# A change to a kernel

A Trainium2 kernel in raw Bass. Each change is traced through the code before it is run; then its result is given, and at the end why.

## The inputs

From the reference program:

~~~python
D_MODEL = 1024
BATCH = 1
SEQ = 1024
DEPTH = 1
DEC_BATCH = 1
DEC_SEQ = 64
PAST_LEN = 512
CHUNK = 64
EPS = 1e-6
SSD_HEADS = 8
SSD_HEAD_DIM = 64
SSD_INNER = SSD_HEADS * SSD_HEAD_DIM
SSD_GROUPS = 2
SSD_STATE = 64
CONV_W = 4
CONV_CH = SSD_INNER + 2 * SSD_GROUPS * SSD_STATE
FOX_HEADS = 4
FOX_HEAD_DIM = 64
FOX_INNER = FOX_HEADS * FOX_HEAD_DIM
FOX_BLOCK = 128
MLP_GROUPS = 4
MLP_GROUP_DIM = 64
MLP_INNER = MLP_GROUPS * MLP_GROUP_DIM
MLP_CHUNK = 128
D_MIX = SSD_INNER + FOX_INNER + MLP_INNER
PROJ_SIZES = (SSD_INNER, CONV_CH, SSD_HEADS, FOX_INNER, FOX_INNER, FOX_INNER, FOX_HEADS, MLP_INNER, MLP_INNER)
D_PROJ = SSD_INNER + CONV_CH + SSD_HEADS + 3 * FOX_INNER + FOX_HEADS + 2 * MLP_INNER
PEER_HEADS = 8
PEER_KEYS = 128
PEER_EXPERTS = PEER_KEYS * PEER_KEYS
PEER_D_KEY = 256
PEER_TOPK = 16
PEER_BLOCK = 256
kernel_name = "hymba_ssd_fox_chunkmlp_peer_stream_step"
~~~

The reference program's inputs, by name, type and shape:

~~~text
x_prompt: float32 [1, 1024, 1024]
x_sample: float32 [1, 64, 1024]
c_prompt: float32 [1, 1024]
c_sample: float32 [1, 1024]
cache_fox_k: float32 [1, 1, 512, 4, 64]
cache_fox_v: float32 [1, 1, 512, 4, 64]
cache_fox_logf: float32 [1, 1, 512, 4]
state_ssm: float32 [1, 1, 8, 64, 64]
state_conv: float32 [1, 1, 3, 768]
norm1_g: float32 [1, 1024]
norm2_g: float32 [1, 1024]
w_ada: float32 [1, 1024, 6144]
b_ada: float32 [1, 6144]
w_in: float32 [1, 1024, 2572]
conv_w: float32 [1, 4, 768]
conv_b: float32 [1, 768]
dt_bias: float32 [1, 8]
a_log: float32 [1, 8]
d_skip: float32 [1, 8]
ssd_norm_g: float32 [1, 512]
q_norm_g: float32 [1, 64]
k_norm_g: float32 [1, 64]
fgate_b: float32 [1, 4]
w_s: float32 [1, 4, 128, 128]
b_s: float32 [1, 4, 128]
w_out: float32 [1, 1024, 1024]
peer_wq: float32 [1, 1024, 2048]
peer_keys: float32 [1, 8, 2, 128, 128]
peer_u: float32 [1, 16384, 1024]
peer_v: float32 [1, 16384, 1024]
~~~

## The kernel

This version passes the check below. Parts that the changes do not touch are left out, as marked.

~~~python
from contextlib import ExitStack
import concourse.bass as bass
from concourse import mybir
F32 = mybir.dt.float32
U32 = mybir.dt.uint32
ALU = mybir.AluOpType
ACT = mybir.ActivationFunctionType
X = mybir.AxisListType.X
P = 128
DM = 1024
KD = DM // P
SEQ, TS, PAST = 1024, 64, 512
NT = SEQ // P
NPAST = PAST // P
EPS = 1e-6
H, HD, G, NS = 8, 64, 2, 64
SI = H * HD
NB = 6
FH, FD = 4, 64
CB = 6 * KD
GONE = -1e30
AUG = 97
PH, PK, TK = 8, 128, 16
NSLOT = PH * TK
RING = 8
BATCH = 2
C_XBC, C_Z, C_QK, C_UM, C_VFD = 0, 768, 1280, 1792, 2304
DPROJ = 2572
N_VFD = 268
S_BIAS, S_SIGN, S_ALOG, S_DSKIP, S_GSSD, S_GQ, S_GK, S_BS = 0, 12, 24, 32, 40, 552, 616, 680
class Chain:
    def __init__(self, eng, sem):
        self.eng, self.sem, self.base, self.n = eng, sem, 0, 0
    def __call__(self, ins):
        ins.then_inc(self.sem, 1)
        self.n += 1
        self.eng.wait_ge(self.sem, self.base + self.n)
    def loop(self, i, per, first):
        self.base, self.n = i * per + first, 0
class Steps:
    def __init__(self, eng, sem):
        self.eng, self.sem, self.n = eng, sem, 0
    def mark(self, ins):
        ins.then_inc(self.sem, 1)
        self.n += 1
    def after(self):
        self.eng.wait_ge(self.sem, self.n)
def prev(eng, sem, value):
    if not isinstance(value, int) or value > 0:
        eng.wait_ge(sem, value)
def build(nc, a, o):
    with ExitStack() as ctx:
        sems = {}
        def sb(name, shape, dt=F32):
            return ctx.enter_context(nc.sbuf_tensor(name, shape, dt))
        def sem(name):
            if name not in sems:
                sems[name] = ctx.enter_context(nc.semaphore(name))
            return sems[name]
        bank = [ctx.enter_context(nc.psum_tensor(f"bank{i}", [P, 512], F32)) for i in range(8)]
        xmid = nc.dram_tensor("xmid", [SEQ + P, DM], F32).ap()
        ident, ones, upto, after = (sb(n, [P, P]) for n in ("ident", "ones", "upto", "after"))
        maskq = sb("maskq", [P, P])
        small = sb("small", [P, 684])
        modc = sb("modc", [P, CB, 2])
        gain1, gain2 = sb("gain1", [P, KD, 2]), sb("gain2", [P, KD, 2])
        badac, n1c, n2c = sb("badac", [P, CB]), sb("n1c", [P, KD]), sb("n2c", [P, KD])
        sel = sb("sel", [P, 2])
        aneg = sb("aneg", [P, H])
        s_const, s_smallin, s_silc, s_mod, s_init = (sem(n) for n in ("consts", "small_in", "silu_c", "mod", "init"))
        dchain, achain, pchain = sem("dve_chain"), sem("act_chain"), sem("pool_chain")
        N_KEYS = 2 * PH * PK
        shared = sb("shared", [P, KD * DPROJ])
        wqT = shared[:, 0:2 * PH * DM].rearrange("p (a n) -> p a n", n=DM)
        keysT = shared[:, 2 * PH * DM:2 * PH * DM + N_KEYS]
        PA = ExitStack()
        def sa(name, shape, dt=F32):
            return PA.enter_context(nc.sbuf_tensor(name, shape, dt))
        with PA:
# ... lines 80 to 84 left out
            g1row = sa("g1row", [P, 2, DM])
            wsT, bsT = sa("wsT", [P, 4, P]), sa("bsT", [P, 4])
            cwc, cbc = sa("cwc", [P, NB, 4]), sa("cbc", [P, NB])
            xt = sa("xt", [P, DM])
            xn = sa("xn", [P, DM])
            hT = sa("hT", [P, KD, P])
            silc = hT[:, :, 0:32]
            xbc = sa("xbc", [P, NB, P + 3])
            xc = sa("xc", [P, NB, P])
            zs = sa("zs", [P, SI])
            um = sa("um", [P, 512])
            xtok = sa("xtok", [P, 640])
            sq = um
            mod_row = (xtok[:, 0:512], um[:, :])
            qa, ka = sa("qa", [P, FH, AUG]), sa("ka", [P, FH, AUG])
            kc, qT = sa("kc", [P, FH, P]), sa("qT", [P, FH, P])
            vt = sa("vt", [P, FH, FD + 1])
            E = sa("E", [P, H * P])
            cbm = sa("cbm", [P, G, P])
            xdt = sa("xdt", [P, SI])
# ... lines 105 to 125 left out
            FIRST = lambda n: isinstance(n, int) and n == 0
            T_OF = lambda n: TS if FIRST(n) else P
            HIST = lambda n: n - 1 if n else NPAST
            HB = lambda n: (HIST(n) + 3) // 4
            HIST_BEFORE = lambda n: sum(FH * HB(m) for m in range(n))
            KEYS_BEFORE = lambda n: sum(FH * (HB(m) + 1) for m in range(n))
            KEY_BANK = lambda n, h, c: 5 + h % 3 if HB(n) == 0 else 6 - c if HB(n) == 1 else 5 + (c + 1) % 3
            @block.sync
            def _(sp):
                sp.dma_start(xn[0:TS, :], a["x_sample"]).then_inc(sem("x_in"), 16)
                sp.wait_ge(sem("silc_clear"), 1)
                sp.dma_start(silc[:, :, 0:2], a["c"]).then_inc(sem("c_in"), 16)
                wv = a["w_ada"].rearrange("(k p) n -> p k n", p=P)
                def ada(c):
                    sp.dma_start(wada[:, c % 2], wv[:, :, 512 * c:512 * c + 512]).then_inc(sem(f"ada_in{c % 2}"), 16)
                ada(0)
                ada(1)
                for dst, src in ((badac[:, :], a["b_ada"]), (n1c[:, :], a["norm1"]), (n2c[:, :], a["norm2"]),
                                 (small[:, :], a["small"]), (wsT[:, :, :], a["w_s"]), (bsT[:, :], a["b_s"]), (cwc[:, :, :], a["conv_w"]),
                                 (cbc[:, :], a["conv_b"]), (pk[:, :, :], a["past_k"].rearrange("(j p) n -> p j n", p=P)),
                                 (plf[:, :, :], a["past_f"].rearrange("(j p) n -> p j n", p=P)), (xbc[:, :, 0:3], a["conv0"])):
                    sp.dma_start(dst, src).then_inc(s_smallin, 16)
                sp.wait_ge(sem("hist_clear"), 2)
                for j in range(NPAST):
                    sp.dma_start(vh[:, j, :, 0:FD], a["past_v"][j * P:(j + 1) * P, :].rearrange("p (h d) -> p h d", h=FH)).then_inc(s_smallin, 16)
                for g in range(G):
                    sp.dma_start(st[64 * g:64 * g + 64, 256 * g:256 * g + 256], a["ssm0"][64 * g:64 * g + 64, :]).then_inc(s_smallin, 16)
# ... lines 153 to 158 left out
                def stores(n, T, kd, vd, fdst, xrow, xsrc, xnext):
                    prev(sp, sem("xmid_ready"), n)
                    sp.dma_start(xt[0:T, :], xsrc).then_inc(sem("x_again"), 16)
                    if xnext is not None:
                        sp.wait_ge(sem("xT"), n + 1)
                        sp.dma_start(xn[:, :], xnext).then_inc(sem("x_in"), 16)
                    else:
                        sp.wait_ge(sem("um_mm"), n + 1)
                        sp.dma_start(keysT, a["keysT"].rearrange("p a b -> p (a b)")).then_inc(sem("keys_in"), 16)
                        sp.dma_start(wqT, a["wqT"]).then_inc(sem("wq_in"), 16)
                    sp.wait_ge(sem("k_norm"), n + 1)
                    sp.dma_start(kd.rearrange("p (h d) -> p h d", h=FH), ka[0:T, :, 0:FD]).then_inc(sem("k_stored"), 16)
                    sp.wait_ge(sem("v_copied"), n + 1)
                    sp.dma_start(vd.rearrange("p (h d) -> p h d", h=FH), vt[0:T, :, 0:FD]).then_inc(sem("v_stored"), 16)
                    sp.wait_ge(sem("lg"), n + 1)
                    sp.dma_start(fdst, lg[0:T, 0:FH]).then_inc(sem("f_stored"), 16)
                    sp.wait_ge(sem("xmid_ready"), n + 1)
                    sp.dma_start(xrow, mix[0:T, :]).then_inc(sem("xmid_stored"), 16)
                stores(0, TS, o["ks"], o["vs"], o["fs"], xmid[SEQ:SEQ + TS, :], a["x_sample"], a["x_prompt"][0:P, :])
                sp.wait_ge(sem("vn"), 1)
                sp.dma_start(o["mlpv"], vn[0:TS, :]).then_inc(sem("vn_stored"), 16)
                sp.wait_ge(sem("state"), 1)
                for g in range(G):
# ... lines 182 to 184 left out
                for t in range(NT):
                    rows = slice(t * P, t * P + P)
                    stores(t + 1, P, o["kp"][rows, :], o["vp"][rows, :], o["fp"][rows, :], xmid[rows, :], a["x_prompt"][rows, :], a["x_prompt"][t * P + P:t * P + 2 * P, :] if t < NT - 1 else None)
                sp.wait_ge(sem("state"), NT + 1)
                for g in range(G):
                    sp.dma_start(o["ssm_p"][64 * g:64 * g + 64, :], st[64 * g:64 * g + 64, 256 * g:256 * g + 256]).then_inc(sem("state_stored"), 16)
                sp.wait_ge(sem("conv_hist"), NT + 1)
                sp.dma_start(o["conv_p"], xbc[:, :, 0:3]).then_inc(sem("state_stored"), 16)
                for name, times in (("k_stored", NT + 1), ("v_stored", NT + 1), ("f_stored", NT + 1), ("xmid_stored", NT + 1),
                                    ("state_stored", 6), ("vn_stored", 1)):
                    sp.wait_ge(sem(name), 16 * times)
            @block.gpsimd
            def _(pool):
                pool.memset(silc[:, :, :], 0.0).then_inc(sem("silc_clear"), 1)
                for tile, value in ((ident, 0.0), (ones, 1.0), (upto, 1.0), (after, 1.0), (maskq, 0.0)):
                    pool.memset(tile[:, :], value).then_inc(pchain, 1)
                pool.wait_ge(pchain, 5)
                for tile, cmp, fill, step, chan in ((ident, ALU.not_equal, 1.0, -1, 1), (upto, ALU.is_ge, 0.0, 1, -1), (after, ALU.is_gt, 0.0, -1, 1),
                                                    (maskq, ALU.is_ge, GONE, -1, 1)):
                    last = pool.affine_select(out=tile[:, :], in_=tile[:, :], pattern=[[step, P]], compare_op=cmp, fill=fill, base=0, channel_multiplier=chan)
                last.then_inc(s_const, 1)
                pool.memset(vh[:, :, :, :], 0.0).then_inc(pchain, 1)
                pool.memset(st[:, :], 0.0).then_inc(sem("hist_clear"), 1)
                pool.wait_ge(pchain, 6)
                pool.memset(vh[:, :, :, FD:FD + 1], 1.0).then_inc(sem("hist_clear"), 1)
                pool.memset(ka[:, :, :], 0.0).then_inc(pchain, 1)
                pool.memset(qa[:, :, :], 0.0).then_inc(pchain, 1)
                pool.memset(vt[:, :, :], 1.0).then_inc(pchain, 1)
                pool.wait_ge(pchain, 9)
                pool.memset(ka[:, :, 96:97], 1.0).then_inc(pchain, 1)
                pool.memset(qa[:, :, 64:65], 1.0).then_inc(s_init, 1)
                pool.wait_ge(pchain, 10)
                pool.memset(segr[:, 0:8], 0.0).then_inc(s_init, 1)
            @block.tensor
            def _(pe):
                def mod_turned(c):
                    if c == 0:
                        pe.wait_ge(sem("sel"), 1)
                    pe.wait_ge(sem("mod_row"), c + 1)
                    for b in range(4):
                        mm = pe.matmul(bank[2][:, 2 * (4 * c + b):2 * (4 * c + b) + 2], mod_row[c % 2][:, b * P:(b + 1) * P], sel[:, :], start=True, stop=True)
                    mm.then_inc(sem("mod_turned"), 1)
                pe.wait_ge(s_silc, 1)
                for c in range(12):
                    pe.wait_ge(sem(f"ada_in{c % 2}"), 16 * (c // 2 + 1))
                    for k in range(KD):
                        j = slice(32 * (k % 4), 32 * (k % 4) + 32)
                        mm = pe.matmul(bank[c % 2][j, :], silc[:, k, :], wada[:, c % 2, k, :], start=(k < 4), stop=(k >= 4), tile_position=(0, 32 * (k % 4)))
                    mm.then_inc(sem("ada_used"), 1)
                    if c:
                        mod_turned(c - 1)
                mod_turned(11)
                def turn(out, src, w):
                    return pe.transpose(out, src, ident[0:w, 0:w])
                def x_turned(n):
                    T = T_OF(n)
                    pe.wait_ge(sem("xn"), n + 1)
                    prev(pe, sem("y_gated"), n)
                    for k in range(KD):
                        mm = turn(bank[k // 4][:, (k % 4) * P:(k % 4) * P + T], xn[0:T, k * P:(k + 1) * P], T)
                    mm.then_inc(sem("xT"), 1)
                x_turned(0)
                for i in range(2 * KD):
                    pe.wait_ge(sem("diag"), i + 1)
                    pe.matmul(bank[2 + i // 4][:, P * (i % 4):P * (i % 4) + P], ones[:, :], diag[:, i % 2, :], start=True, stop=True).then_inc(sem("gate_row"), 1)
                pe.wait_ge(sem("setup_read"), 1)
                for j in range(NPAST):
# ... lines 252 to 255 left out
                    pe.matmul(bank[5][:, 0:FH], upto[:, :], plf[:, j, :], start=True, stop=True)
                    pe.matmul(bank[5][:, 8:8 + FH], ones[:, :], plf[:, j, :], start=True, stop=True).then_inc(sem("past_sum"), 1)
                    pe.wait_ge(sem("past_sum_used"), j + 1)
                    if j:
# ... lines 260 to 263 left out
                def tile(n):
# ... lines 265 to 286 left out
                    pe.matmul(bank[7][0:T, 384:396], upto[0:T, 0:T], lg[0:T, :], start=True, stop=True)
                    pe.matmul(bank[7][:, 400:412], ones[0:T, :], lg[0:T, :], start=True, stop=True).then_inc(sem("sums"), 1)
                    pe.wait_ge(sem("seg_rhs"), n + 1)
                    pe.wait_ge(sem("z_silu"), n + 1)
# ... lines 291 to 317 left out
                    pe.wait_ge(sem("um_gelu"), n + 1)
# ... lines 319 to 331 left out
                    for h in range(H):
                        mm = pe.matmul(bank[0][0:T, h * HD:(h + 1) * HD], E[0:T, h * T:(h + 1) * T], xdt[0:T, h * HD:(h + 1) * HD], start=True, stop=True)
                    pe.matmul(bank[1][0:T, :], xc[:, 5, 0:T], st[:, :], start=True, stop=True).then_inc(sem("y_mm"), 1)
                    pe.matmul(bank[4][:, :], xtok[0:T, SI:SI + P], xde[0:T, :], start=True, stop=True).then_inc(sem("state_mm"), 1)
                    pe.wait_ge(sem("q_max"), n + 1)
                    for h in range(FH):
# ... lines 338 to 356 left out
                    def weigh(h):
                        pe.wait_ge(sem("pT_exp"), KEYS_BEFORE(n) + (HB(n) + 1) * (h + 1))
                        probs, own = ((pT, pT[:, 8, :]), (pT2, pown))[h % 2]
                        for j in range(HT):
                            pe.matmul(bank[2][0:T, h * 65:h * 65 + 65], probs[:, j, 0:T], vh[:, j, h, :], start=(j == 0), stop=False)
                        pe.matmul(bank[2][0:T, h * 65:h * 65 + 65], own[0:T, 0:T], vt[0:T, h, :], start=(HT == 0), stop=True).then_inc(sem("pv"), 1)
                    by_key(0)
                    for h in range(1, FH):
# ... lines 365 to 387 left out
                for n in range(NT + 1):
                    tile(n)
            @block.scalar
            def _(act):
                then = Chain(act, achain)
                act.wait_ge(sem("c_in"), 16)
                act.activation(silc[:, :, 0:2], silc[:, :, 0:2], ACT.Silu).then_inc(s_silc, 1)
                act.wait_ge(s_smallin, 16 * 17)
                act.activation(aneg[:, :], small[:, S_ALOG:S_ALOG + H], ACT.Exp).then_inc(sem("a_exp"), 1)
                def power(out, src, mean_of, done):
                    then(act.activation(out, src, ACT.Ln, scale=1.0 / mean_of, bias=EPS))
                    act.activation(out, out, ACT.Exp, scale=-0.5).then_inc(sem(done), 1)
                def x_gained(n):
                    T = T_OF(n)
                    act.wait_ge(sem("xT"), n + 1)
                    prev(act, sem("um_mm"), n)
                    ci = 1 if FIRST(n) else 0
                    if FIRST(n):
                        act.wait_ge(s_mod, 1)
                    for k in range(4, 8):
                        ins = act.activation(hT[:, k, 0:T], bank[1][:, (k - 4) * P:(k - 4) * P + T], ACT.Identity, scale=gain1[:, k, ci:ci + 1], bias=modc[:, k, ci:ci + 1])
                    ins.then_inc(sem("hT_act"), 1)
                act.wait_ge(sem("x_in"), 16)
                then(act.activation(E[0:TS, :], xn[0:TS, :], ACT.Square, accum_out=ssum[0:TS, :]))
                power(rstd[0:TS, :], ssum[0:TS, :], DM, "rstd")
                for c in range(12):
                    act.wait_ge(sem("ada_used"), c + 1)
                    if c >= 2:
                        act.wait_ge(sem("mod_turned"), c - 1)
                    act.activation(mod_row[c % 2], bank[c % 2][:, :], ACT.Copy).then_inc(sem("mod_row"), 1)
                x_gained(0)
                for j in range(NPAST):
                    act.wait_ge(sem("past_turned"), j + 1)
                    act.activation(kh[0:AUG, :, j * P:(j + 1) * P], bank[6][0:AUG, :].rearrange("p (h n) -> p h n", h=FH), ACT.Copy).then_inc(sem("past_kept"), 1)
                def tile(n):
                    T, HT, last = T_OF(n), HIST(n), n == NT
                    act.wait_ge(sem("xbc_mm"), n + 1)
                    prev(act, sem("conv_hist"), n)
                    act.activation(xbc[:, 0:4, 3:3 + T], bank[2][:, :].rearrange("p (b n) -> p b n", b=4)[:, :, 0:T], ACT.Copy)
                    act.activation(xbc[:, 4:6, 3:3 + T], bank[3][:, 0:256].rearrange("p (b n) -> p b n", b=2)[:, :, 0:T], ACT.Copy).then_inc(sem("xbc_copied"), 1)
                    act.wait_ge(sem("fd"), n + 1)
                    then(act.activation(fab[0:T, :], fd[0:T, :], ACT.Abs))
                    then(act.activation(fe[0:T, :], fab[0:T, :], ACT.Exp, scale=-1.0))
                    act.activation(fl[0:T, :], fe[0:T, :], ACT.Ln, bias=1.0).then_inc(sem("fd_ln"), 1)
                    act.wait_ge(sem("qk_mm"), n + 1)
                    prev(act, sem("mlp_out"), n)
                    act.activation(sq[0:T, :], bank[5][0:T, :], ACT.Square).then_inc(sem("qk_sq"), 1)
                    act.wait_ge(sem("qk_sum"), n + 1)
                    power(qr[0:T, :], qs[0:T, :], FD, "qk_rstd")
                    act.wait_ge(sem("z_mm"), n + 1)
                    prev(act, sem("y_gated"), n)
                    act.activation(zs[0:T, :], bank[4][0:T, :], ACT.Silu).then_inc(sem("z_silu"), 1)
                    act.wait_ge(sem("conv_sum"), n + 1)
                    act.activation(xc[:, :, 0:T], xc[:, :, 0:T], ACT.Silu).then_inc(sem("conv"), 1)
                    act.wait_ge(sem("um_mm"), n + 1)
                    prev(act, sem("mlp_out"), n)
                    act.activation(um[0:T, :], bank[6][0:T, :], ACT.Gelu_apprx_tanh).then_inc(sem("um_gelu"), 1)
                    act.wait_ge(sem("sums_used"), n + 1)
                    act.activation(expac[0:T, :], bank[7][0:T, 388:396], ACT.Exp)
                    act.activation(cdec[:, :], bank[7][:, 404:412], ACT.Exp).then_inc(sem("decays"), 1)
                    act.wait_ge(sem("seg"), n + 1)
                    prev(act, sem("pv"), n * 4)
                    for c in range(2 * T // P):
                        ins = act.activation(E[0:T, 512 * c:512 * c + 512], bank[4 + c][0:T, :], ACT.Exp)
                    ins.then_inc(sem("E"), 1)
                    act.wait_ge(sem("kT_mm"), n + 1)
                    act.activation(kc[0:AUG, :, 0:T], bank[2][0:AUG, :].rearrange("p (h n) -> p h n", h=FH)[:, :, 0:T], ACT.Copy).then_inc(sem("kT"), 1)
                    act.wait_ge(sem("qT_mm"), 2 * n + 1)
                    act.activation(qT[0:AUG, :, 0:T], bank[3][0:AUG, :].rearrange("p (h n) -> p h n", h=FH)[:, :, 0:T], ACT.Copy).then_inc(sem("qT"), 1)
                    act.wait_ge(sem("qT_mm"), 2 * n + 2)
                    act.activation(qT[0:AUG, :, 0:T], bank[3][0:AUG, :].rearrange("p (h n) -> p h n", h=FH)[:, :, 0:T], ACT.Copy).then_inc(sem("qT"), 1)
                    for h in range(FH):
                        for c in range(HB(n) + 1):
# ... lines 461 to 468 left out
                            if c < HB(n):
                                w = min(4, HT - 4 * c)
                                ins = act.activation((pT, pT2)[h % 2][:, 4 * c:4 * c + w, 0:T], bank[bk][:, :].rearrange("p (j n) -> p j n", j=4)[:, 0:w, 0:T], ACT.Exp)
                            else:
                                ins = act.activation((pT[0:T, 8, 0:T], pown[0:T, 0:T])[h % 2], bank[bk][0:T, 0:T], ACT.Exp)
                            ins.then_inc(sem("pT_exp"), 1)
                        if h == 2:
                            act.wait_ge(sem("v_var"), n + 1)
                            act.wait_ge(sem("y_gated"), n + 1)
                            then(act.activation(y2[0:T, :], y[0:T, :], ACT.Square, accum_out=ysum[0:T, :]))
                            norms = [(vr[0:T, :], var[0:T, :], 64, "v_rstd"), (yr[0:T, :], ysum[0:T, :], SI, "y_sq")]
                            if not last:
                                act.wait_ge(sem("x_in"), 16 * n + 32)
                                prev(act, sem("xmid_stored"), n * 16)
                                then(act.activation(mix[:, :], xn[:, :], ACT.Square, accum_out=ssum[:, :]))
                                norms.append((rstd[:, :], ssum[:, :], DM, "rstd"))
                            for out, src, mean_of, _ in norms:
                                then(act.activation(out, src, ACT.Ln, scale=1.0 / mean_of, bias=EPS))
                            for out, _, _, done in norms:
                                act.activation(out, out, ACT.Exp, scale=-0.5).then_inc(sem(done), 1)
                    if 0 < n < NT:
                        act.wait_ge(sem("pv"), n * 4 + 4)
                        act.activation(kh[0:AUG, :, (n - 1) * P:n * P], kc[0:AUG, :, :], ACT.Copy)
                        act.activation(vh[:, n - 1, :, :].rearrange("p h d -> p (h d)"), vt[:, :, :].rearrange("p h d -> p (h d)"), ACT.Copy).then_inc(sem("hist_kept"), 1)
                    else:
                        act.sem_inc(sem("hist_kept"), 1)
                    for half in range(2):
                        act.wait_ge(sem("mixT_mm"), 2 * n + half + 1)
                        act.activation(mixT[:, 4 * half:4 * half + 4, 0:T], bank[6 + half][:, :].rearrange("p (j n) -> p j n", j=4)[:, :, 0:T], ACT.Copy).then_inc(sem("mixT"), 1)
                    if not last:
                        x_gained(n + 1)
                for n in range(NT + 1):
                    tile(n)
            @block.vector
            def _(dve):
                then = Chain(dve, dchain)
                def bc(ap, shape):
                    return ap.broadcast_to(shape)
                dve.wait_ge(s_const, 1)
                then(dve.tensor_tensor(sel[:, :], ident[:, 0:2], ident[:, 32:34], ALU.add))
                then(dve.tensor_tensor(sel[:, :], sel[:, :], ident[:, 64:66], ALU.add))
                dve.tensor_tensor(sel[:, :], sel[:, :], ident[:, 96:98], ALU.add).then_inc(sem("sel"), 1)
                dve.wait_ge(s_smallin, 16 * 17)
                dve.wait_ge(sem("mod_turned"), 12)
                then(dve.tensor_tensor(modc[:, :, :], bank[2][:, 0:96].rearrange("p (b c) -> p b c", c=2), bc(badac[:, :].rearrange("p (b c) -> p b c", c=1), [P, CB, 2]), ALU.add))
                for gain, nrm, at in ((gain1, n1c, 8), (gain2, n2c, 32)):
                    then(dve.tensor_scalar(gain[:, :, :], modc[:, at:at + KD, :], 1.0, None, ALU.add))
                    then(dve.tensor_tensor(gain[:, :, :], gain[:, :, :], bc(nrm[:, :].rearrange("p (b c) -> p b c", c=1), [P, KD, 2]), ALU.mult))
                then(dve.memset(fcar[:, :], 0.0))
                dve.sem_inc(s_mod, 1)
                def x_scaled(n):
                    T = T_OF(n)
                    dve.wait_ge(sem("rstd"), n + 1)
                    dve.tensor_scalar(xn[0:T, :], xn[0:T, :], rstd[0:T, 0:1], None, ALU.mult).then_inc(sem("xn"), 1)
                def x_gained(n):
                    T = T_OF(n)
                    ci = 1 if FIRST(n) else 0
                    dve.wait_ge(sem("xT"), n + 1)
                    prev(dve, sem("um_mm"), n)
                    for k in range(4):
                        ins = dve.tensor_scalar(hT[:, k, 0:T], bank[0][:, k * P:k * P + T], gain1[:, k, ci:ci + 1], modc[:, k, ci:ci + 1], ALU.mult, ALU.add)
                    ins.then_inc(sem("hT_dve"), 1)
                x_scaled(0)
                x_gained(0)
                dve.wait_ge(s_const, 1)
                for i in range(2 * KD):
                    if i >= 2:
                        dve.wait_ge(sem("gate_row"), i - 1)
                    dve.tensor_scalar(diag[:, i % 2, :], ident[:, :], modc[:, 16 + i % KD, i // KD:i // KD + 1], None, ALU.mult).then_inc(sem("diag"), 1)
                dve.wait_ge(sem("gate_row"), 2 * KD)
                for i in range(4):
# ... lines 540 to 545 left out
                dve.wait_ge(s_init, 2)
                dve.wait_ge(s_mod, 1)
                for j in range(NPAST):
                    if j:
# ... lines 550 to 552 left out
                    then(dve.scalar_tensor_tensor(ka[:, :, 64], bank[5][:, 0:FH], -1.0, fcar[:, :], ALU.mult, ALU.subtract))
                    dve.tensor_tensor(fcar[:, :], fcar[:, :], bank[5][:, 8:8 + FH], ALU.add).then_inc(sem("past_sum_used"), 1)
                    dve.wait_ge(sem("past_sum_used"), j + 1)
                def tile(n):
# ... lines 557 to 576 left out
                    if not smp:
                        dve.wait_ge(sem("pv"), n * 4)
                        dve.wait_ge(sem("hist_kept"), n)
                    dve.tensor_copy(vt[0:T, :, 0:FD], bank[7][0:T, 0:256].rearrange("p (h d) -> p h d", h=FH)).then_inc(sem("v_copied"), 1)
                    dve.wait_ge(sem("fd_ln"), n + 1)
                    then(dve.scalar_tensor_tensor(dtc[0:T, :], fd[0:T, :], 0.0, fl[0:T, :], ALU.max, ALU.add))
                    prev(dve, sem("f_stored"), n * 16)
                    dve.tensor_scalar(lg[0:T, 0:FH], dtc[0:T, 0:FH], -1.0, None, ALU.mult)
                    dve.tensor_tensor(lg[0:T, FH:12], dtc[0:T, FH:12], aneg[0:T, :], ALU.mult).then_inc(sem("lg"), 1)
                    dve.wait_ge(sem("lg"), n + 1)
                    prev(dve, sem("out_mm"), n)
                    dve.tensor_tensor(segr[0:T, 0:H * T].rearrange("p (h n) -> p h n", h=H), bc(upto[0:T, 0:T].rearrange("p (h n) -> p h n", h=1), [T, H, T]),
                                      bc(lg[0:T, FH:12].rearrange("p (h n) -> p h n", n=1), [T, H, T]), ALU.mult).then_inc(sem("seg_rhs"), 1)
                    dve.wait_ge(sem("qk_sq"), n + 1)
                    dve.tensor_reduce(qs[0:T, :], sq[0:T, :].rearrange("p (h d) -> p h d", d=FD), X, ALU.add).then_inc(sem("qk_sum"), 1)
                    dve.wait_ge(sem("qk_rstd"), n + 1)
                    prev(dve, sem("k_stored"), n * 16)
                    for dst, at, gcol in ((qa, 0, S_GQ), (ka, 4, S_GK)):
# ... lines 595 to 604 left out
                    dve.wait_ge(sem("k_aug"), n + 1)
                    dve.tensor_tensor(fcar[:, :], fcar[:, :], bank[7][:, 400:404], ALU.add).then_inc(sem("sums_used"), 1)
                    dve.wait_ge(sem("xtok_mm"), n + 1)
                    prev(dve, sem("state_mm"), n)
# ... lines 609 to 616 left out
                    dve.wait_ge(sem("E"), n + 1)
# ... lines 618 to 636 left out
                    dve.wait_ge(sem("um_gelu"), n + 1)
# ... lines 638 to 645 left out
                    then(dve.tensor_tensor(vn[0:T, :], cen[0:T, :], cen[0:T, :], ALU.mult))
                    dve.tensor_reduce(var[0:T, :], g3(vn[0:T, :]), X, ALU.add).then_inc(sem("v_var"), 1)
                    dve.wait_ge(sem("y_mm"), n + 1)
                    dve.wait_ge(sem("decays"), n + 1)
# ... lines 650 to 659 left out
                    then(ins)
                    for g in range(G):
                        r, c = slice(64 * g, 64 * g + 64), slice(256 * g, 256 * g + 256)
                        ins = dve.tensor_tensor(st[r, c], st[r, c], bank[4][r, c], ALU.add)
                    ins.then_inc(sem("state"), 1)
                    prev(dve, sem("xmid_stored"), n * 16)
                    dve.wait_ge(sem("y_sq"), n + 1)
                    dve.scalar_tensor_tensor(mix[0:T, 0:SI], y[0:T, :], yr[0:T, 0:1], small[0:T, S_GSSD:S_GSSD + SI], ALU.mult, ALU.mult).then_inc(sem("mix_y"), 1)
                    dve.wait_ge(sem("v_rstd"), n + 1)
                    dve.tensor_tensor(g3(vn[0:T, :]), g3(cen[0:T, :]), gc(vr[0:T, :]), ALU.mult).then_inc(sem("vn"), 1)
                    if not last:
                        x_scaled(n + 1)
                    dve.wait_ge(sem("mlp_mm"), n + 1)
                    then(dve.tensor_tensor(g3(cen[0:T, :]), g3(bank[3][0:T, 0:256]), gc(bsT[0:T, :]), ALU.add))
                    dve.tensor_tensor(mix[0:T, 768:1024], cen[0:T, :], um[0:T, 0:256], ALU.mult).then_inc(sem("mlp_out"), 1)
                    dve.wait_ge(sem("pv"), n * 4 + 4)
                    o3 = bank[2][0:T, 0:260].rearrange("p (h d) -> p h d", h=FH)
                    then(dve.reciprocal(rden[0:T, :], o3[:, :, FD]))
                    dve.tensor_tensor(g3(mix[0:T, 512:768]), o3[:, :, 0:FD], gc(rden[0:T, :]), ALU.mult).then_inc(sem("fox_out"), 1)
                    if not last:
                        x_gained(n + 1)
# ... lines 681 to 684 left out
                    then(ins)
                    dve.tensor_tensor(mix[0:T, :], mix[0:T, :], xt[0:T, :], ALU.add).then_inc(sem("xmid_ready"), 1)
                tile(0)
                dve.wait_ge(sem("state_stored"), 48)
# ... lines 689 to 694 left out
        with ExitStack() as PB:
            def sp_(name, shape, dt=F32):
                return PB.enter_context(nc.sbuf_tensor(name, shape, dt))
# ... lines 698 to 720 left out
            TB = lambda n: P if n else TS
            SLOTS = lambda n: NSLOT if n else NSLOT // 2
            BEFORE = lambda n: n * NSLOT - NSLOT // 2 if n else 0
            heads = lambda n: PH if n else PH // 2
            flat = lambda ap: ap.rearrange("p h k -> p (h k)")
            NSTAGE = NSLOT // BATCH
            AT_SQUARE, AT_H2, AT_SHIFT, AT_TURN, AT_TURNED = 6, 8, 9, 10, 11
            AT_S, AT_COPY = range(12, 44), (21, 29, 37, 45)
            SEARCH, PER_QUARTER = 22, 8
            AT_GK, AT_INDEX, AT_EXP, AT_GATES = 56, 56, 58, 59
            FOLDS = (0, 1, 2, 3, 8, 9, 10, 11, 4, 5, 6, 7, 12, 13, 14, 15)
            AFTER_TURN, AFTER_S = 9, (11, 12, 15, 15)
            QUARTER = lambda n, c: c if n else (0, 2, 1, 3)[c]
            S_BANK = lambda n, c: 2 + c if n else 4 + c % 2
            TURN_BANK = lambda n: 4 if n else 6
            SUM_BANK = lambda n: 0 if n % 2 else 6
            FINISH_AT = 3
            def row_source(i):
                r, k = divmod(i, KD)
                r = (1, 3, 0, 2, 4, 5)[r]
                return (gain2[:, k, r % 2:r % 2 + 1], modc[:, 24 + k, r % 2:r % 2 + 1], modc[:, 40 + k, r % 2:r % 2 + 1])[r // 2]
            def row_part_of(i):
                r, k = divmod(i, KD)
                return mrow[(1, 3, 0, 2, 4, 5)[r]][:, 512 * (k // 4):512 * (k // 4) + 512]
            def stages(n, j):
                m = NSTAGE * BATCH // SLOTS(n)
                return range(j * m, (j + 1) * m)
            @block.sync
            def _(sp):
                for half in (slice(0, TS), slice(TS, P)):
                    sp.dma_start(xs[0][half, :], xmid[SEQ:SEQ + TS, :]).then_inc(sem("xm_in"), 16)
                for n in range(NT + 1):
                    if n == 0:
                        sp.wait_ge(sem("h2"), 1)
                        sp.dma_start(xs[1][:, :], xmid[0:P, :]).then_inc(sem("xm_in"), 16)
                    sp.wait_ge(sem("y_ready"), n + 1)
                    if n + 2 <= NT:
                        sp.dma_start(xs[n % 2][:, :], xmid[(n + 1) * P:(n + 2) * P, :]).then_inc(sem("xm_in"), 16)
                    sp.dma_start(o["yp"][(n - 1) * P:n * P, :] if n else o["ys"], yout[0:TB(n), :]).then_inc(sem("y_stored"), 16)
                sp.wait_ge(sem("y_stored"), 16 * (NT + 1))
            @block.gpsimd
            def _(pool):
                pool.iota(iota[:, :], [[1, TK]], base=0, channel_multiplier=0, allow_small_or_imprecise_dtypes=True).then_inc(sem("iota"), 1)
                for n in range(NT + 1):
                    for k in range(SLOTS(n)):
                        if k == 0:
                            pool.wait_ge(sem("routed"), n + 1)
                            pool.sem_inc(sem("pool_fence"), 1)
                        pool.wait_ge(sem("slot_free"), BEFORE(n) + k + 1)
                        pool.sem_inc(sem("pool_fence"), 1)
                        pool.indirect_dma_start(ring[:, k % RING, :], None, a["uv"], bass.IndirectOffsetOnAxis(flat(eidxs[n % 2][:, :, :])[:, k:k + 1], 0)).then_inc(sem(f"landed{k % RING}"), 16)
            @block.tensor
            def _(pe):
                def row_part(i):
                    pe.wait_ge(sem("diag2"), i + 1)
                    if i >= 8:
                        pe.wait_ge(sem("row2_read"), i // 4 - 1)
                    pe.matmul(bank[6 + (i // 4) % 2][:, P * (i % 4):P * (i % 4) + P], ones[:, :], dg[:, i % 2, :], start=True, stop=True).then_inc(sem("row2"), 1)
                def front(n, stage):
                    if stage == AT_TURN:
# ... lines 781 to 795 left out
                def peer(n, j):
                    T = TB(n)
                    if j == 0:
                        prev(pe, sem("sum_read"), n - 1)
                    for k in range(j * BATCH, (j + 1) * BATCH):
                        pe.wait_ge(sem("dg"), BEFORE(n) + k + 1)
                        for c in range(2):
                            mm = pe.matmul(bank[SUM_BANK(n) + c][0:T, :], dg[:, k % RING, 0:T], ring[:, k % RING, DM + 512 * c:DM + 512 * c + 512],
                                           start=(k == 0), stop=(k == SLOTS(n) - 1))
                        mm.then_inc(sem("slot_free"), 1)
# ... lines 806 to 835 left out
            def _(act):
                own = Steps(act, sem("act_steps"))
                def front(n, stage):
                    if stage == AT_SQUARE:
# ... lines 840 to 845 left out
                        own.after()
                        act.activation(rs2[:, :], rs2[:, :], ACT.Exp, scale=-0.5).then_inc(sem("rs2"), 1)
                    if stage == AT_TURNED:
                        act.wait_ge(sem("h2T_mm"), n + 1)
# ... lines 850 to 853 left out
                    if stage in AT_COPY:
# ... lines 855 to 857 left out
                        part, at = (slice(0, P), c) if n else (slice(TS * (c % 2), TS * (c % 2) + TS), c // 2)
                        act.activation(s[part, 512 * at:512 * at + 512], bank[S_BANK(n, c)][part, :], ACT.Copy).then_inc(sem("s_copied"), 1)
                    if stage == AT_EXP:
                        act.wait_ge(sem("best"), n + 1)
                        act.activation(gks[n % 2][:, 0:heads(n), :], gks[n % 2][:, 0:heads(n), :], ACT.Exp).then_inc(sem("gk_exp"), 1)
                def peer(n, j):
                    T = TB(n)
# ... lines 865 to 907 left out
            def _(dve):
# ... lines 909 to 919 left out
                def top16(vals, work, rows_of, width, step):
                    v, ix = vals
                    half = slice(0, 8) if step < 3 else slice(8, 16)
                    for i in rows_of:
                        seg = work[:, i * width:(i + 1) * width]
                        if step in (0, 3):
                            ins = dve.max(v[:, i, half], seg)
                        elif step in (1, 4):
                            ins = dve.max_index(ix[:, i, half], v[:, i, half], seg)
                        else:
                            ins = dve.match_replace(seg, v[:, i, half], seg, 2 * GONE)
                    own.mark(ins)
                def pairs(c):
                    hs = slice(2 * c, 2 * c + 2)
                    of = lambda i: tv[:, 4 * c:4 * c + 4].rearrange("p (h i) a -> p h i a", i=2)[:, :, i, :]
                    own.after()
                    dve.tensor_copy(tf[:, 4 * c:4 * c + 4], ti[:, 4 * c:4 * c + 4])
                    own.mark(dve.tensor_tensor(cand[:, 512 * c:512 * c + 512].rearrange("p (h a b) -> p h a b", h=2, a=TK),
                                               of(0).unsqueeze(3).broadcast_to([P, 2, TK, TK]), of(1).unsqueeze(2).broadcast_to([P, 2, TK, TK]), ALU.add))
                def where(c):
                    hs = slice(2 * c, 2 * c + 2)
                    own.after()
                    dve.tensor_scalar(bpa[:, hs], bp[:, hs], 4, None, ALU.logical_shift_right)
                    own.mark(dve.tensor_scalar(bpb[:, hs], bp[:, hs], 15, None, ALU.bitwise_and))
                    own.after()
                    dve.tensor_copy(af[:, hs], bpa[:, hs])
                    own.mark(dve.tensor_copy(bf[:, hs], bpb[:, hs]))
# ... lines 947 to 1018 left out
                def peer(n, j):
                    for k in range(j * BATCH, (j + 1) * BATCH):
                        sl = k % RING
                        dve.wait_ge(sem(f"landed{sl}"), (BEFORE(n) // RING + k // RING + 1) * 16)
                        ins = dve.tensor_tensor_reduce(ring[:, sl, 0:DM], ring[:, sl, 0:DM], h2s[n % 2][:, :], 1.0, 0.0, ALU.mult, ALU.add, dots[:, k:k + 1])
                    ins.then_inc(sem("dots"), 1)
                def finish(n):
                    T = TB(n)
                    ci = 0 if n else 1
                    dve.wait_ge(sem("slot_free"), BEFORE(n) + SLOTS(n) + RING)
                    prev(dve, sem("y_stored"), n * 16)
                    for c in range(2):
                        ins = dve.tensor_tensor(yout[0:T, 512 * c:512 * c + 512], bank[SUM_BANK(n) + c][0:T, :], mrow[4 + ci][0:T, 512 * c:512 * c + 512], ALU.mult)
                    ins.then_inc(sem("sum_read"), 1)
                    dve.wait_ge(sem("sum_read"), n + 1)
                    dve.tensor_tensor(yout[0:T, :], yout[0:T, :], xs[n % 2][0:T, :], ALU.add).then_inc(sem("y_ready"), 1)
# ... lines 1035 to 1046 left out
def kernel(**x):
# ... lines 1048 to 1074 left out
    a = {n: nc.dram_tensor(f"in_{n}", v.shape, F32, kind="ExternalInput").ap() for n, v in arrays.items()}
    o = {n: nc.dram_tensor(f"out_{n}", s, F32, kind="ExternalOutput").ap() for n, s in outs.items()}
# ... lines 1077 to 1085 left out
~~~

## The check

Each version is built for the chip and then run in the instruction-level simulator with its race detector on. The run must end, and the outputs must be finite and agree with the reference within bounds. A version can fail by a data race, a semaphore race, a deadlock, NaN or inf, wrong values, a read of memory that it has not written, or a refusal by the build. The simulator fills memory that was never written with NaN and refuses most reads of bytes that still belong to an earlier tile. The race detector takes semaphore waits and drains, with what follows from them, as order. Queue order serves between TensorE's matmuls and transposes, except in the row-tile case below; on another engine it does not order a compute instruction's write after an earlier compute instruction's read, whatever the distance. It also counts as data races, when nothing orders them, two engines on one PSUM bank and 32-partition quadrant, reads included; two matmuls from different row tiles of one tiling mode into one bank and quadrant; and two Pool instructions in which different Q7 cores both read or both write the same 16 partitions, the cores being counted from each operand's start partition. A wait on an engine's compute instruction covers its earlier compute instructions. Most reads of SBUF or PSUM bytes last written under another tensor's name are refused, padding included.

## Change 1, to the kernel above

~~~diff
--- before.py
+++ after.py
@@ -65,7 +65,7 @@
         modc = sb("modc", [P, CB, 2])
         gain1, gain2 = sb("gain1", [P, KD, 2]), sb("gain2", [P, KD, 2])
         badac, n1c, n2c = sb("badac", [P, CB]), sb("n1c", [P, KD]), sb("n2c", [P, KD])
-        sel = sb("sel", [P, 2])
+        silc = sb("silc", [P, KD, 2])
         aneg = sb("aneg", [P, H])
         s_const, s_smallin, s_silc, s_mod, s_init = (sem(n) for n in ("consts", "small_in", "silu_c", "mod", "init"))
         dchain, achain, pchain = sem("dve_chain"), sem("act_chain"), sem("pool_chain")
@@ -88,14 +88,13 @@
             xt = sa("xt", [P, DM])
             xn = sa("xn", [P, DM])
             hT = sa("hT", [P, KD, P])
-            silc = hT[:, :, 0:32]
             xbc = sa("xbc", [P, NB, P + 3])
             xc = sa("xc", [P, NB, P])
             zs = sa("zs", [P, SI])
             um = sa("um", [P, 512])
             xtok = sa("xtok", [P, 640])
             sq = um
-            mod_row = (xtok[:, 0:512], um[:, :])
+            mod_row = (xtok[0:2, 0:512], um[0:2, :])
             qa, ka = sa("qa", [P, FH, AUG]), sa("ka", [P, FH, AUG])
             kc, qT = sa("kc", [P, FH, P]), sa("qT", [P, FH, P])
             vt = sa("vt", [P, FH, FD + 1])
@@ -132,9 +131,8 @@
             KEY_BANK = lambda n, h, c: 5 + h % 3 if HB(n) == 0 else 6 - c if HB(n) == 1 else 5 + (c + 1) % 3
             @block.sync
             def _(sp):
+                sp.dma_start(silc[:, :, :], a["c"]).then_inc(sem("c_in"), 16)
                 sp.dma_start(xn[0:TS, :], a["x_sample"]).then_inc(sem("x_in"), 16)
-                sp.wait_ge(sem("silc_clear"), 1)
-                sp.dma_start(silc[:, :, 0:2], a["c"]).then_inc(sem("c_in"), 16)
                 wv = a["w_ada"].rearrange("(k p) n -> p k n", p=P)
                 def ada(c):
                     sp.dma_start(wada[:, c % 2], wv[:, :, 512 * c:512 * c + 512]).then_inc(sem(f"ada_in{c % 2}"), 16)
@@ -195,7 +193,6 @@
                     sp.wait_ge(sem(name), 16 * times)
             @block.gpsimd
             def _(pool):
-                pool.memset(silc[:, :, :], 0.0).then_inc(sem("silc_clear"), 1)
                 for tile, value in ((ident, 0.0), (ones, 1.0), (upto, 1.0), (after, 1.0), (maskq, 0.0)):
                     pool.memset(tile[:, :], value).then_inc(pchain, 1)
                 pool.wait_ge(pchain, 5)
@@ -215,21 +212,36 @@
                 pool.memset(qa[:, :, 64:65], 1.0).then_inc(s_init, 1)
                 pool.wait_ge(pchain, 10)
                 pool.memset(segr[:, 0:8], 0.0).then_inc(s_init, 1)
+                then = Chain(pool, sem("pool_steps"))
+                mhalf = badac[:, 0:8]
+                pool.wait_ge(s_mod, 1)
+                then(pool.memset(mhalf, -0.5))
+                def power(out, src, mean_of, made, n, done):
+                    pool.wait_ge(sem(made), n + 1)
+                    then(pool.tensor_scalar(out, src, 1.0 / mean_of, EPS, ALU.mult, ALU.add))
+                    pool.tensor_tensor(out, out, mhalf[0:out.shape[0], 0:out.shape[1]], ALU.pow).then_inc(sem(done), 1)
+                power(rstd[0:TS, :], ssum[0:TS, :], DM, "x_sq", 0, "rstd")
+                for n in range(NT + 1):
+                    T = T_OF(n)
+                    power(qr[0:T, :], qs[0:T, :], FD, "qk_sum", n, "qk_rstd")
+                    power(vr[0:T, :], var[0:T, :], 64, "v_var", n, "v_rstd")
+                    if n < NT:
+                        power(rstd[:, :], ssum[:, :], DM, "x_sq", n + 1, "rstd")
+                    power(yr[0:T, :], ysum[0:T, :], SI, "y_sq", n, "y_rstd")
             @block.tensor
             def _(pe):
                 def mod_turned(c):
                     if c == 0:
-                        pe.wait_ge(sem("sel"), 1)
+                        pe.wait_ge(s_const, 1)
                     pe.wait_ge(sem("mod_row"), c + 1)
                     for b in range(4):
-                        mm = pe.matmul(bank[2][:, 2 * (4 * c + b):2 * (4 * c + b) + 2], mod_row[c % 2][:, b * P:(b + 1) * P], sel[:, :], start=True, stop=True)
+                        mm = pe.transpose(bank[2][:, 2 * (4 * c + b):2 * (4 * c + b) + 2], mod_row[c % 2][:, b * P:(b + 1) * P], ident[0:2, 0:2])
                     mm.then_inc(sem("mod_turned"), 1)
                 pe.wait_ge(s_silc, 1)
                 for c in range(12):
                     pe.wait_ge(sem(f"ada_in{c % 2}"), 16 * (c // 2 + 1))
                     for k in range(KD):
-                        j = slice(32 * (k % 4), 32 * (k % 4) + 32)
-                        mm = pe.matmul(bank[c % 2][j, :], silc[:, k, :], wada[:, c % 2, k, :], start=(k < 4), stop=(k >= 4), tile_position=(0, 32 * (k % 4)))
+                        mm = pe.matmul(bank[c % 2][0:2, :], silc[:, k, :], wada[:, c % 2, k, :], start=(k == 0), stop=(k == KD - 1))
                     mm.then_inc(sem("ada_used"), 1)
                     if c:
                         mod_turned(c - 1)
@@ -391,12 +403,9 @@
             def _(act):
                 then = Chain(act, achain)
                 act.wait_ge(sem("c_in"), 16)
-                act.activation(silc[:, :, 0:2], silc[:, :, 0:2], ACT.Silu).then_inc(s_silc, 1)
+                act.activation(silc[:, :, :], silc[:, :, :], ACT.Silu).then_inc(s_silc, 1)
                 act.wait_ge(s_smallin, 16 * 17)
                 act.activation(aneg[:, :], small[:, S_ALOG:S_ALOG + H], ACT.Exp).then_inc(sem("a_exp"), 1)
-                def power(out, src, mean_of, done):
-                    then(act.activation(out, src, ACT.Ln, scale=1.0 / mean_of, bias=EPS))
-                    act.activation(out, out, ACT.Exp, scale=-0.5).then_inc(sem(done), 1)
                 def x_gained(n):
                     T = T_OF(n)
                     act.wait_ge(sem("xT"), n + 1)
@@ -408,13 +417,12 @@
                         ins = act.activation(hT[:, k, 0:T], bank[1][:, (k - 4) * P:(k - 4) * P + T], ACT.Identity, scale=gain1[:, k, ci:ci + 1], bias=modc[:, k, ci:ci + 1])
                     ins.then_inc(sem("hT_act"), 1)
                 act.wait_ge(sem("x_in"), 16)
-                then(act.activation(E[0:TS, :], xn[0:TS, :], ACT.Square, accum_out=ssum[0:TS, :]))
-                power(rstd[0:TS, :], ssum[0:TS, :], DM, "rstd")
+                act.activation(E[0:TS, :], xn[0:TS, :], ACT.Square, accum_out=ssum[0:TS, :]).then_inc(sem("x_sq"), 1)
                 for c in range(12):
                     act.wait_ge(sem("ada_used"), c + 1)
                     if c >= 2:
                         act.wait_ge(sem("mod_turned"), c - 1)
-                    act.activation(mod_row[c % 2], bank[c % 2][:, :], ACT.Copy).then_inc(sem("mod_row"), 1)
+                    act.activation(mod_row[c % 2], bank[c % 2][0:2, :], ACT.Copy).then_inc(sem("mod_row"), 1)
                 x_gained(0)
                 for j in range(NPAST):
                     act.wait_ge(sem("past_turned"), j + 1)
@@ -432,14 +440,13 @@
                     act.wait_ge(sem("qk_mm"), n + 1)
                     prev(act, sem("mlp_out"), n)
                     act.activation(sq[0:T, :], bank[5][0:T, :], ACT.Square).then_inc(sem("qk_sq"), 1)
-                    act.wait_ge(sem("qk_sum"), n + 1)
-                    power(qr[0:T, :], qs[0:T, :], FD, "qk_rstd")
                     act.wait_ge(sem("z_mm"), n + 1)
                     prev(act, sem("y_gated"), n)
                     act.activation(zs[0:T, :], bank[4][0:T, :], ACT.Silu).then_inc(sem("z_silu"), 1)
                     act.wait_ge(sem("conv_sum"), n + 1)
                     act.activation(xc[:, :, 0:T], xc[:, :, 0:T], ACT.Silu).then_inc(sem("conv"), 1)
                     act.wait_ge(sem("um_mm"), n + 1)
+                    act.wait_ge(sem("qk_sum"), n + 1)
                     prev(act, sem("mlp_out"), n)
                     act.activation(um[0:T, :], bank[6][0:T, :], ACT.Gelu_apprx_tanh).then_inc(sem("um_gelu"), 1)
                     act.wait_ge(sem("sums_used"), n + 1)
@@ -472,20 +479,13 @@
                             else:
                                 ins = act.activation((pT[0:T, 8, 0:T], pown[0:T, 0:T])[h % 2], bank[bk][0:T, 0:T], ACT.Exp)
                             ins.then_inc(sem("pT_exp"), 1)
+                        if h == 1 and not last:
+                            act.wait_ge(sem("x_in"), 16 * n + 32)
+                            prev(act, sem("xmid_stored"), n * 16)
+                            act.activation(mix[:, :], xn[:, :], ACT.Square, accum_out=ssum[:, :]).then_inc(sem("x_sq"), 1)
                         if h == 2:
-                            act.wait_ge(sem("v_var"), n + 1)
                             act.wait_ge(sem("y_gated"), n + 1)
-                            then(act.activation(y2[0:T, :], y[0:T, :], ACT.Square, accum_out=ysum[0:T, :]))
-                            norms = [(vr[0:T, :], var[0:T, :], 64, "v_rstd"), (yr[0:T, :], ysum[0:T, :], SI, "y_sq")]
-                            if not last:
-                                act.wait_ge(sem("x_in"), 16 * n + 32)
-                                prev(act, sem("xmid_stored"), n * 16)
-                                then(act.activation(mix[:, :], xn[:, :], ACT.Square, accum_out=ssum[:, :]))
-                                norms.append((rstd[:, :], ssum[:, :], DM, "rstd"))
-                            for out, src, mean_of, _ in norms:
-                                then(act.activation(out, src, ACT.Ln, scale=1.0 / mean_of, bias=EPS))
-                            for out, _, _, done in norms:
-                                act.activation(out, out, ACT.Exp, scale=-0.5).then_inc(sem(done), 1)
+                            act.activation(y2[0:T, :], y[0:T, :], ACT.Square, accum_out=ysum[0:T, :]).then_inc(sem("y_sq"), 1)
                     if 0 < n < NT:
                         act.wait_ge(sem("pv"), n * 4 + 4)
                         act.activation(kh[0:AUG, :, (n - 1) * P:n * P], kc[0:AUG, :, :], ACT.Copy)
@@ -504,10 +504,6 @@
                 then = Chain(dve, dchain)
                 def bc(ap, shape):
                     return ap.broadcast_to(shape)
-                dve.wait_ge(s_const, 1)
-                then(dve.tensor_tensor(sel[:, :], ident[:, 0:2], ident[:, 32:34], ALU.add))
-                then(dve.tensor_tensor(sel[:, :], sel[:, :], ident[:, 64:66], ALU.add))
-                dve.tensor_tensor(sel[:, :], sel[:, :], ident[:, 96:98], ALU.add).then_inc(sem("sel"), 1)
                 dve.wait_ge(s_smallin, 16 * 17)
                 dve.wait_ge(sem("mod_turned"), 12)
                 then(dve.tensor_tensor(modc[:, :, :], bank[2][:, 0:96].rearrange("p (b c) -> p b c", c=2), bc(badac[:, :].rearrange("p (b c) -> p b c", c=1), [P, CB, 2]), ALU.add))
@@ -663,7 +659,7 @@
                         ins = dve.tensor_tensor(st[r, c], st[r, c], bank[4][r, c], ALU.add)
                     ins.then_inc(sem("state"), 1)
                     prev(dve, sem("xmid_stored"), n * 16)
-                    dve.wait_ge(sem("y_sq"), n + 1)
+                    dve.wait_ge(sem("y_rstd"), n + 1)
                     dve.scalar_tensor_tensor(mix[0:T, 0:SI], y[0:T, :], yr[0:T, 0:1], small[0:T, S_GSSD:S_GSSD + SI], ALU.mult, ALU.mult).then_inc(sem("mix_y"), 1)
                     dve.wait_ge(sem("v_rstd"), n + 1)
                     dve.tensor_tensor(g3(vn[0:T, :]), g3(cen[0:T, :]), gc(vr[0:T, :]), ALU.mult).then_inc(sem("vn"), 1)
~~~

### Trace

1. Hunks in diff order.
- `sel` goes; `silc` becomes its own tensor [128, 8, 2]. The view `hT[:, :, 0:32]` goes, and `mod_row` shrinks to partitions 0:2 of `xtok` and `um`.
- Sync: the load of `c` moves first, without its `silc_clear` wait.
- Pool: the `silc` memset goes. `pool_steps`, `mhalf = badac[:, 0:8]` and `power` for rstd, qr, vr and yr are added, with semaphores `x_sq`, `y_sq`, `y_rstd`.
- TensorE: the ada product is one eight-matmul group into `bank[c % 2][0:2, :]`; `mod_turned` uses transposes.
- ScalarE: `power` and its chains go, Squares signal `x_sq`/`y_sq`, the `qk_sum` wait moves to before the Gelu, and the `v_var` wait goes.
- VectorE: the `sel` adds go; the wait `y_sq` becomes `y_rstd`.

2. `silc`. Sync writes all 16 columns and increments `c_in`; ScalarE waits `c_in` 16, applies Silu in place and increments `s_silc`; TensorE waits for 1. Every byte read was written under the name `silc`. Growth is 56 bytes per partition at face value; the sum cannot be formed. Does anything still need the old zeros in `hT`? The printed `hT` writes cover 0:T of every k (0..3 VectorE, 4..7 ScalarE). The projection reads lie in `tile`, partly left out; the old zeros covered only columns 0..31, all inside T=64, and were overwritten anyway.

3. Ada group. For c=0, k=0 has start and k=7 has stop, K=128, M=2, N=512, one bank. The old form needed `sel` to add four strips; now the whole sum lies in rows 0 and 1. Bank reuse: at c=2 TensorE rewrites bank 0, read by ScalarE's copy 0. During c=1 it ran `mod_turned(0)`, which waits `mod_row` ≥ 1. At c=11 it writes bank 1, last read by copy 9; `mod_turned(9)`, run at c=10, waits for 10. `mod_turned(11)` waits for 12, so `x_turned(0)` finds banks 0 and 1 free.

4. Transposes. Input [2, 128], identity `ident[0:2, 0:2]`, output [128, 2] fp32 at columns 2*(4c+b). c=11, b=3 gives columns 94:96, matching `bank[2][:, 0:96]` with c=2 innermost. The Trainium skill's PSUM page says an fp32 transpose is a legal TensorE write with the input dtype kept. A transpose may clear bits over the bank, but nothing accumulates there. `ident` is ready: `s_const` is on the last affine_select, and the wait covers the earlier ones; Pool has no foreign wait before it, so nothing cycles.

5. `mod_row` buffers. Copy c=2 overwrites `xtok[0:2]`, read by `mod_turned(0)`; ScalarE waits `mod_turned` ≥ 1. Later writers: `sq` after `qk_mm` 1, a later TensorE event than `mod_turned` 12; `xtok` after `xtok_mm`. Could partitions 2:127 have been relied on as written? The printed read `xtok[0:T, SI:SI + P]` lies outside columns 0:512 entirely, and `um` is written 0:T before use.

6. `mhalf` in `badac`. The DMA wrote `badac` under that name; VectorE reads it for `modc`, and chained steps through `then(dve.memset(fcar...))` finish before `dve.sem_inc(s_mod, 1)`. Pool waits `s_mod` 1 before its memset, so both the DMA write and the read are ordered. No printed later line reads `badac`. Widths: qs has 512/64 = 8 columns, var 4, the others 1; eight suffice.

7. Is Pool legal here? All operands are SBUF tensors, none in PSUM. `tensor_scalar` with two immediates gives sum/mean_of + EPS, the same argument as the old Ln; raising it to -0.5 equals Exp(-0.5·Ln). The `then` on the first step orders the in-place second. The Trainium skill does not say whether Pool takes `ALU.pow` in a tensor_tensor, so this remains a residual risk. Every operand starts at partition 0, so each core keeps its own 16 partitions throughout.

8. Counts for rstd. `x_sq` is 1 after setup, 2 after tile 0, 9 after tile 7; Pool waits 1, then n+2: 2 at n=0, 6 at n=4, 9 at n=7, none at n=8. `rstd` follows to 9, and `x_scaled(8)` waits 9. `ssum` reuse: Square in tile n needs `x_in` 16n+32, whose DMA waits `xT` n+1, after `xn` n+1, after `rstd` n+1. That holds the new `ssum` write behind Pool's read, and Pool's new `rstd` write behind VectorE's read.

9. qr and qs. VectorE writes qs and signals `qk_sum` n+1; Pool works, signals `qk_rstd`; VectorE waits. In the next tile VectorE rewrites qs after that wait, and Pool rewrites qr after `qk_sum` n+2, which covers VectorE's earlier reads. `sq` is `um`: the Gelu overwrites what the reduce reads. `act.wait_ge(sem("qk_sum"), n + 1)` stands directly before it, which closes that.

10. Removed waits. ScalarE no longer passes `qk_sum` before z_silu and conv, nor `v_var` at h==2. z_silu writes `zs`, conv rewrites `xc`; neither is touched by qk_sum's reduce. `z_silu` still covers ScalarE's bank 5 read, since `sq` precedes it. VectorE's later use of qr never was covered by `z_silu`. TensorE's waits around seg are in `tile`, partly left out. `v_var` is followed in VectorE's queue by `y_gated`, still awaited.

11. var and vr: Pool reads var after `v_var`; VectorE reaches the next var write after its `v_rstd` wait. Pool's next vr write waits `v_var` n+2, later than VectorE's vr read. ysum and yr: ScalarE's next ysum write waits `y_gated` n+2, after VectorE's `y_rstd` n+1 wait, after Pool's read. The same route orders ScalarE's consecutive `y2` writes.

12. `mix`. ScalarE now writes all of `mix` at h==1, earlier than before. Old contents: `xmid_stored` 16n says the tile n-1 DMA landed, after `xmid_ready`. New contents: VectorE's first printed write waits `y_rstd` n+1, hence Pool's wait on `y_sq` n+1, which covers the earlier ScalarE Square. Both sides are ordered. `xn` is safe too: x_scaled(n+1) waits `rstd` n+2, after that Square.

13. Deadlock? Could Pool's fixed order stick? For n: qk_sum, v_var, x_sq n+2, y_sq n+1. VectorE gives qk_sum, v_var, then y_gated before waiting y_rstd. ScalarE gives x_sq at h==1 and y_sq at h==2, the same order. The h==1 wait needs a load that sync issues after `xmid_ready` n and `xT` n+1; between stores(0) and stores(1) sync waits only for tile 0 events in the printed lines. At setup, Pool waits `s_mod`, which needs mod_turned 12; ScalarE's copies no longer wait for rstd, and VectorE signals s_mod before x_scaled(0). No cycle. At n=8 both sides skip x_sq.

14. Weighing: no fault is found. The riskiest access is the early `mix` and `ssum` write at h==1, closed by the `xmid_stored` wait, the `x_in` wait and `dve.wait_ge(sem("y_rstd"), n + 1)`. What remains is the builder's view of Pool's pow, and the left-out part of `tile`. The forecast is a pass.

Verdict before the run: it passes the check (chance of passing: 84 in 100).

### Result

The version passed the check. It also gave the right result on a Trainium2 chip.

## Why change 1 passed

A near version failed with a data race:

~~~text
RaceCondition: Single-core race (core 0)
WRITE(um) without proper synchronization with prior op READ(um) which is DVE instruction #79, but this WRITE is only synchronized with DVE instructions through #73.
Prior Instruction I-3708 : DVE TensorReduce wait:S[qk_sq]>=1 out=[dt.float32@qs_set:[[8, 64], [1, 8]]] in=[dt.float32@um_set:[[512, 64], [64, 8], [1, 64]]] op=AluOpType.add axis=AxisListType.X  update:S[qk_sum]++1
Current Instruction I-2933 : ACT Activation wait:S[um_mm]>=1 out=[dt.float32@um_set:[[512, 64], [1, 512]]] in=[dt.float32@bank6_set:[[512, 64], [1, 512]], 0, 1, 0] func=ActivationFunctionType.Gelu_apprx_tanh  update:S[um_gelu]++1
~~~

From that version to this one:

~~~diff
--- before.py
+++ after.py
@@ -214,5 +214,7 @@
                 pool.memset(segr[:, 0:8], 0.0).then_inc(s_init, 1)
                 then = Chain(pool, sem("pool_steps"))
-                mhalf = aneg
+                mhalf = badac[:, 0:8]
+                pool.wait_ge(s_mod, 1)
+                then(pool.memset(mhalf, -0.5))
                 def power(out, src, mean_of, made, n, done):
                     pool.wait_ge(sem(made), n + 1)
@@ -445,4 +447,5 @@
                     act.activation(xc[:, :, 0:T], xc[:, :, 0:T], ACT.Silu).then_inc(sem("conv"), 1)
                     act.wait_ge(sem("um_mm"), n + 1)
+                    act.wait_ge(sem("qk_sum"), n + 1)
                     prev(act, sem("mlp_out"), n)
                     act.activation(um[0:T, :], bank[6][0:T, :], ACT.Gelu_apprx_tanh).then_inc(sem("um_gelu"), 1)
~~~

The weakest place is `um`, which is also `sq`. VectorE's `tensor_reduce` reads `sq` and increments `qk_sum`; later ScalarE's Gelu overwrites the same bytes. In the kernel before the change, `act.wait_ge(sem("qk_sum"), n + 1)` stood before `power(qr...)` on ScalarE, ahead of the Gelu in that queue. The change moves that power to Pool and would take the wait with it. The version keeps it by placing `act.wait_ge(sem("qk_sum"), n + 1)` just before `act.activation(um[0:T, :], ...)`.

The near version lacks that line. Its message names the pair: the reduce (I-3708, DVE #79) reads `um`, and the Gelu (I-2933) writes it, waiting on `um_mm` and synchronized with VectorE only through #73. The wait on `um_mm` does not reach the reduce. The rule comes from the check's statement and the message: a write needs a semaphore path from the other engine's earlier read. The `mhalf` hunk is unrelated to this race; what `mhalf = aneg` alone would give was not run.

The other moved pieces hold too: `xmid_stored` and `y_rstd` bracket the early `mix` write, and `s_mod` orders the memset into `badac`.

The trace in hindsight. Step 9 decided it: it named the `um`/`sq` overwrite and the line that closes it. One false clause in step 13: "ScalarE's copies no longer wait for rstd". They never waited on `rstd`; the removed waits were on `act_chain`, and `rstd` was incremented by ScalarE itself. Its finding of no cycle is unaffected. Step 1 lists `y_sq` among the added semaphores, but the name was there before: it followed the Exp that finished `yr`, and now it follows the Square, while `y_rstd` marks the finished `yr`. Recounted and right: `x_sq` 1, 2, 9; 64 - 8 = 56 bytes; `mod_turned(9)` waiting for 10. Steps 10 and 11 place the `y_gated` increment in VectorE's left-out lines, and steps 5, 9 and 13 lean partly on left-out parts of `tile`. The pass and the chip result settle the doubt in step 7 about `ALU.pow` on Pool.

To carry over. When work moves from one engine to another, list every buffer that the removed semaphore wait also protected, aliases such as `sq = um` included, and check that each later overwrite on the old engine still has a wait covering the other engine's read.
